# A change to a kernel

A Trainium2 kernel in Tile. Each change is traced through the code before it is run; then its result is given, and at the end why.

## The inputs

From the reference program:

~~~python
D_MODEL = 1024
BATCH = 1
SEQ = 256
DEPTH = 2
POOL_WINDOWS = (2, 4, 8, 16)
POOL_GROUPS = len(POOL_WINDOWS)
POOL_GROUP_DIM = D_MODEL // POOL_GROUPS
POOL_WIDTH = POOL_GROUPS * POOL_GROUP_DIM
ATTN_GROUPS = ((128, 1), (512, 4), (2048, 16))
HEADS_PER_GROUP = 4
N_HEADS = HEADS_PER_GROUP * len(ATTN_GROUPS)
HEAD_DIM = D_MODEL // 8
ATTN_WIDTH = N_HEADS * HEAD_DIM
ATTN_OUT = HEADS_PER_GROUP * HEAD_DIM
Q_BLOCK = 64
NEG_INF = -1e30
N_BUCKETS = 32
MAX_DISTANCE = 1024
D_FF = ((8 * D_MODEL // 3 + 255) // 256) * 256
CONV_WIDTH = 3
EPS = 1e-6
SPLITS = [int(s) for s in np.cumsum([POOL_WIDTH, ATTN_WIDTH, ATTN_WIDTH, ATTN_WIDTH, D_MODEL])]
IN_WIDTH = POOL_WIDTH + 3 * ATTN_WIDTH + 2 * D_MODEL
kernel_name = "hybrid_pool_dilated_attn_convffn_encoder"
_drawn_inputs = setup_inputs
def setup_inputs(seed: int = 0) -> dict:
    key = jax.random.key(seed)
    ks = jax.random.split(key, 16)
    f32 = jnp.float32
    def nrm(k, shape, scale):
        return jax.random.normal(k, shape, f32) * scale
    return {
        "x": nrm(ks[0], (BATCH, SEQ, D_MODEL), 1.0),
        "w_in": nrm(ks[1], (DEPTH, D_MODEL, IN_WIDTH), D_MODEL ** -0.5),
        "w_pool": nrm(ks[2], (DEPTH, POOL_GROUPS, POOL_GROUP_DIM, POOL_GROUP_DIM), POOL_GROUP_DIM ** -0.5),
        "pool_scale": 1.0 + nrm(ks[3], (DEPTH, POOL_WIDTH), 0.02),
        "w_a": nrm(ks[4], (DEPTH, POOL_WIDTH, D_MODEL), POOL_WIDTH ** -0.5),
        "w_b": nrm(ks[5], (DEPTH, ATTN_OUT, D_MODEL), ATTN_OUT ** -0.5),
        "w_o": nrm(ks[6], (DEPTH, D_MODEL, D_MODEL), D_MODEL ** -0.5),
        "norm1": 1.0 + nrm(ks[7], (DEPTH, D_MODEL), 0.02),
        "norm2": 1.0 + nrm(ks[8], (DEPTH, D_MODEL), 0.02),
        "w_up": nrm(ks[9], (DEPTH, D_MODEL, 2 * D_FF), D_MODEL ** -0.5),
        "conv_w": nrm(ks[10], (DEPTH, CONV_WIDTH, D_FF), CONV_WIDTH ** -0.5),
        "conv_b": nrm(ks[11], (DEPTH, D_FF), 0.01),
        "w_down": nrm(ks[12], (DEPTH, D_FF, D_MODEL), D_FF ** -0.5),
        "rel_bias": nrm(ks[13], (N_BUCKETS, N_HEADS), 0.2),
        "norm_f": 1.0 + nrm(ks[14], (D_MODEL,), 0.02),
    }
def setup_inputs(seed=0):
    import zlib
    import numpy as np
    out = dict(_drawn_inputs(seed))
    spreads = {}
    factors = {'pool_scale': 4.464,
     'norm1': 3.899,
     'norm2': 2.82,
     'conv_b': 8.0,
     'rel_bias': 3.55,
     'norm_f': 2.887}
    for name, (base, spread) in spreads.items():
        noise = np.random.default_rng([zlib.crc32(name.encode()), seed]).standard_normal(out[name].shape)
        drawn = base * np.exp(spread * noise) if base else spread * noise
        out[name] = __import__('jax').numpy.asarray(drawn.astype(out[name].dtype))
    for name, factor in factors.items():
        out[name] = (out[name] * factor).astype(out[name].dtype)
    return out
~~~

## The kernel

This version passes the check below. Parts that the changes do not touch are left out, as marked.

~~~python
from contextlib import ExitStack
import numpy as np
import concourse.bass as bass
import concourse.tile as tile
from concourse import mybir
from concourse._compat import with_exitstack
from concourse.masks import make_identity
F32 = mybir.dt.float32
F32R = mybir.dt.float32r
AF = mybir.ActivationFunctionType
ALU = mybir.AluOpType
AX = mybir.AxisListType
P = 128
D = 1024
S = 256
DEPTH = 2
KD = D // P
HD = 128
HPG = 4
NG = 3
NH = HPG * NG
AW = NH * HD
DFF = 2816
NF = DFF // P
EPS = 1e-6
NEG = -(2.0**100)
WINDOWS = (2, 4, 8, 16)
PAD = 8
C_Q, C_K, C_V, C_GP, C_GA = 1024, 1024 + AW, 1024 + 2 * AW, 1024 + 3 * AW, 2048 + 3 * AW
NT = 5
WARM = (5, 1)
PAIRS = (0, 1)
POOLED = {15: 0, 17: 1, 19: 2, 21: 3}
ORDER = "a0 g0 v0 a1 g1 a2 g2 a3 g3 a4 g4 r5 d0 d1 d2 d3 d4"
RING = 16
TWOS = (16, 20, 24, 28, 32, 36, 39, 43, 47, 51, 55)
VISITS = {
# ... lines 38 to 40 left out
HALVES = (slice(0, 512), slice(512, D))
SEGMENTS = (HALVES, (slice(0, 512), slice(512, 768), slice(768, D)))
def _buckets(rel):
    n = -rel
    ret = (n < 0).astype(np.int32) * 16
    n = np.abs(n)
    large = 8 + (np.log(np.maximum(n, 1) / 8) / np.log(1024 / 8) * 8).astype(np.int32)
    large = np.minimum(large, 15)
    return (ret + np.where(n < 8, n, large)).astype(np.int32)
# ... lines 50 to 62 left out
def _edge_table():
    rows = []
    for w in WINDOWS:
        h = w // 2
        left = [w / (i + h) for i in range(h)]
        right = [w / (S - i + h) for i in range(S - h + 1, S)]
        rows.append(left + right + [1.0] * (16 - w + 1))
    return np.asarray(rows, np.float32).reshape(1, 64)
class Weights:
    RAW, BUFS, LOOK = 3, 5, 3
    def __init__(self, tc, pool, idle):
        self.tc, self.nc, self.pool, self.idle = tc, tc.nc, pool, idle
        self.loads, self.pieces = [], []
        self.n_loaded, self.n_split, self.n_got = 0, 0, 0
        self.raw, self.split = {}, {}
        self.live = set()
        self.behind, self.n_behind = (), 0
        self.n_scaled, self.gains = 0, None
        self.due = 0
    def add(self, src, shape, cuts, tag=None):
        n = len(self.loads)
        self.loads.append((src, shape, tag))
        return [(n, cut, c_shape) for cut, c_shape in cuts]
    def use(self, pieces, slots=()):
        slots = list(slots) + [None] * len(pieces)
        self.pieces += [p + (slot,) for p, slot in zip(pieces, slots)]
    def load(self, upto):
        while self.n_loaded < min(upto, len(self.loads)):
            src, shape, tag = self.loads[self.n_loaded]
            name = f"raw{self.n_loaded}"
            if tag is None:
                t = self.pool.tile([P, *shape], F32, tag="raw", bufs=self.RAW, name=name)
            else:
                t = self.idle.tile([P, *shape], F32, tag=tag, name=name)
            parts = [(t[:, :, j], one) for j, one in enumerate(src)] if type(src) is tuple else [(t, src)]
            for out, one in parts:
                self.nc.sync.dma_start(out=out, in_=one)
            self.raw[self.n_loaded] = t
            self.n_loaded += 1
    def load_by(self, n):
        src, shape, tag = self.loads[self.n_loaded]
        t = self.pool.tile([P, *shape], F32, tag="raw", bufs=self.RAW, name=f"raw{self.n_loaded}")
        self.raw[self.n_loaded] = t
        self.n_loaded += 1
        step = shape[0] // n
        for c in range(0, shape[0], step):
            self.nc.sync.dma_start(out=t[:, c : c + step], in_=src[:, c : c + step])
            yield
    def queue_behind(self, insts, n):
        self.behind, self.n_behind = insts, self.n_split + n
    def _split(self, upto):
# ... lines 114 to 116 left out
        while self.n_split < len(self.pieces):
            i = self.n_split
            n, cut, shape, slot = self.pieces[i]
            if i >= upto and (slot is None or i >= max(upto, first + 2) or i >= upto + 4 or i < 4):
                break
            if slot is None and len(self.live) == self.BUFS:
                break
            self.load(n + 1)
# ... lines 125 to 132 left out
    def open_next(self):
        nc, i = self.nc, self.n_split
        n, cut, shape, slot = self.pieces[i]
        if slot is None:
            self.live.add(i)
            h, l = (
                self.pool.tile([P, *shape], F32R, tag=tag, bufs=self.BUFS, name=f"{tag}{i}")
                for tag in ("wh", "wl")
            )
        else:
            tag, part, of = (*slot, 0, 1)[:3]
            if part == 0:
                self.shared = self.idle.tile([P, of, 2, *shape], F32R, tag=tag, name=f"{tag}{i}")
# ... lines 146 to 149 left out
        if i >= self.n_scaled:
            return [(
                lambda: nc.scalar.copy(out=h, in_=src),
                lambda: nc.vector.tensor_sub(out=l, in0=src, in1=h.bitcast(F32)),
            )]
        def scaled(j):
            k = (i * shape[0] + j) % KD
            g = self.gains[:, k : k + 1]
            return (
                lambda: nc.scalar.activation(h[:, j], src[:, j], AF.Copy, scale=g),
                lambda: nc.vector.scalar_tensor_tensor(
                    out=l[:, j], in0=src[:, j], scalar=g, in1=h[:, j].bitcast(F32),
                    op0=ALU.mult, op1=ALU.subtract,
                ),
            )
        return [scaled(j) for j in range(shape[0])]
    def get(self, look=LOOK):
        i = self.n_got
        self.n_got += 1
        self._split(i + 1 + look)
        return i, self.split[i]
    def ahead(self, n):
        self._split(self.n_got + n)
    def free(self, i):
        self.live.discard(i)
@with_exitstack
def encoder(ctx, tc, x, w_in, w_pool, pool_scale, w_a, w_b, w_o, norm1, norm2, w_up, conv_w,
            conv_b, w_down, rel_bias, norm_f, onehot, edges, out):
    nc = tc.nc
    const = ctx.enter_context(tc.tile_pool(name="const", bufs=1))
    wpool = ctx.enter_context(tc.tile_pool(name="weights", bufs=1))
    big = ctx.enter_context(tc.tile_pool(name="big", bufs=1))
    sm = ctx.enter_context(tc.tile_pool(name="small", bufs=2))
    acc = ctx.enter_context(tc.tile_pool(name="acc", bufs=4, space=bass.MemoryType.PSUM))
    mmp = ctx.enter_context(tc.tile_pool(name="mmp", bufs=4, space=bass.MemoryType.PSUM))
    dram = ctx.enter_context(tc.tile_pool(name="dram", bufs=1, space=bass.MemoryType.DRAM))
    W = Weights(tc, wpool, big)
    def cols(w, c0):
        src = w[:, c0 : c0 + 256].rearrange("(k p) c -> p k c", p=P)
        return W.add(
            src, (8, 256), [((lambda t, j=j: t[:, :, j * P : (j + 1) * P]), (8, P)) for j in (0, 1)]
        )
    def rows(w, r0, n=2, c0=0, width=1024, tag=None, pieces=2):
        src = w[r0 : r0 + n * P, c0 : c0 + width].rearrange("(k p) c -> p k c", p=P)
        h = n // pieces
        return W.add(
            src, (n, width), [((lambda t, j=j: t[:, j * h : (j + 1) * h, :]), (h, width)) for j in range(pieces)],
            tag,
        )
    for l in range(DEPTH):
        for g in range(2):
            c0 = C_V + g * 512
            slots = (("m2", 0, 2), ("m2", 1, 2), ("ybig",), ("at2",)) if g == 0 else ()
            for j in range(l > 0 and g == 0, 2):
                tag = "k1" if l == 0 and g == 1 and j == 0 else None
                W.use(rows(w_in[l], j * 512, 4, c0, 512, tag), slots[2 * j : 2 * j + 2])
        if l == 0:
            W.n_scaled = len(W.pieces)
        def half_of(w, c0, half, n):
            for j in range(n):
                W.use(rows(w, j * 512, 4, c0 + half.start, 512))
# ... lines 211 to 213 left out
            half_of(w_in[l], c0, HALVES[0], 2)
        for c in PAIRS:
            q = cols(w_in[l], C_Q + c * 256)
            k = cols(w_in[l], C_K + c * 256)
            if c == 0:
                pool = W.add(
                    w_pool[l].rearrange("g (k p) c -> p (g k) c", p=P), (8, 256),
                    [((lambda t, j=j: t[:, 4 * j : 4 * j + 4, :]), (4, 256)) for j in range(2)],
                )
                q.insert(1, pool[0])
                k.insert(1, pool[1])
            W.use(q + k)
        half_of(w_in[l], C_V + 1024, HALVES[0], 2)
        for half in HALVES:
            half_of(w_in[l], C_GP, half, 2)
        for half in HALVES:
            half_of(w_a[l], 0, half, 2)
            half_of(w_in[l], C_GA, half, 2)
            half_of(w_b[l], 0, half, 1)
        for c in range(4):
            W.use(rows(w_o[l], c * 256))
        slots = (("v1",), ("ybig",), ("at2",))
        for kind, n in ORDER.split():
            n = int(n)
            if kind == "v":
                if l + 1 < DEPTH:
                    W.use(rows(w_in[l + 1], 0, 4, C_V, 512), (("m2", 0, 2), ("m2", 1, 2)))
                continue
            for j in range(2):
                if kind == "d":
                    W.use(rows(w_down[l], (4 * n + 2 * j) * P))
                elif kind == "r":
                    src = w_up[l][j * 512 : (j + 1) * 512].rearrange("(k p) c -> p k c", p=P)
                    c0 = (4 * n * P, 4 * n * P + DFF)
                    W.use(
                        W.add(
                            tuple(src[:, :, c : c + 256] for c in c0), (4, 2, 256),
                            [
                                ((lambda t, j=j: t[:, 2 * j : 2 * j + 2].rearrange("p k h c -> p k (h c)")), (2, 512))
                                for j in (0, 1)
                            ],
                        )
                    )
                else:
                    p = rows(w_up[l], j * 512, 4, (kind == "g") * DFF + 4 * n * P, 512)
                    W.use(p, slots[2 * j : 2 * j + 2] if (kind, n) == ("a", 0) else ())
        W.use(rows(w_down[l], (NF - 2) * P))
    h = const.tile([P, 2, D], F32, name="h")
    xv = x[0].rearrange("(m t) d -> m t d", t=2)
    def gain(src):
        g = sm.tile([P, 2 * D], F32, tag="gain", bufs=1, name="gain")[:, 0:D]
        nc.sync.dma_start(out=g, in_=src.partition_broadcast(P))
        return g
    ident = const.tile([P, P], F32, name="ident")
    mhalf = const.tile([P, 1], F32, name="mhalf")
    gcol = const.tile([P, KD], F32, name="gcol")
    def begin():
        rows8 = sm.tile([KD, P], F32, tag="gain", bufs=1, name="grows")
        nc.scalar.dma_start(out=rows8, in_=norm1[0].rearrange("(k p) -> k p", p=P))
        first, second = W.load_by(4), W.load_by(2)
        def part_of_x(t, n):
            nc.sync.dma_start(out=h[:, t, HALVES[n]], in_=xv[:, t, HALVES[n]])
        part_of_x(0, 0)
        next(first)
        part_of_x(1, 0)
        for _ in range(3):
            next(first)
        part_of_x(0, 1)
        part_of_x(1, 1)
        for _ in range(2):
            next(second)
        W.load(4)
        ones = sm.tile([P, P], F32, tag="s", name="ones")
        nc.vector.memset(ones, 1.0)
        make_identity(nc, ident)
        nc.vector.memset(mhalf, -0.5)
        ps = mmp.tile([P, P], F32, tag="mm", name="gain_ps")
        warm(ps, ones, WARM[0])
        nc.tensor.transpose(ps[:, 0:KD], rows8, ident[:KD, :KD])
        nc.vector.tensor_copy(gcol, ps[:, 0:KD])
        ps = mmp.tile([P, P], F32, tag="mm", name="warm_ps")
        warm(ps, ones, WARM[1])
        return lambda n: warm(ps, ones, n)
    def warm(ps, a, n):
        for _ in range(n):
            nc.tensor.matmul(ps, a, a, start=True, stop=True)
    prm = const.tile([P, DEPTH, 96], F32, name="prm")
    hps = const.tile([P, DEPTH, 8], F32, name="hps")
    edge = const.tile([P, 4, 16], F32, name="edge")
    def load_params():
        nc.sync.dma_start(out=edge.rearrange("p a b -> p (a b)"), in_=edges[0].partition_broadcast(P))
        for l in range(DEPTH):
            rowst = sm.tile([96, P], F32, tag="s", name="prow")
            nc.sync.dma_start(out=rowst[0:66, :], in_=conv_w[l].rearrange("w (f p) -> (w f) p", p=P))
            nc.sync.dma_start(out=rowst[66:88, :], in_=conv_b[l].rearrange("(f p) -> f p", p=P))
            nc.sync.dma_start(out=rowst[88:96, :], in_=pool_scale[l].rearrange("(f p) -> f p", p=P))
            pt = mmp.tile([P, 512], F32, tag="mm", name="prm_ps")
            nc.tensor.transpose(pt[:, :96], rowst, ident[:96, :96])
            nc.vector.tensor_copy(prm[:, l, :], pt[:, :96])
            nc.vector.tensor_scalar_mul(hps[:, l, :], prm[:, l, 88:96], 0.5)
    bt = const.tile([P, HPG, NT * P], F32, name="bt")
    def load_bias():
        oh = big.tile([P, NT * 256], F32, tag="ybig", name="onehot_sb")
        nc.gpsimd.memset(oh, 0.0)
        rb = sm.tile([P, P], F32, tag="s", name="rb")
        nc.gpsimd.memset(rb, 0.0)
        for r in (0, 64):
            nc.sync.dma_start(out=oh[r : r + 33, :], in_=onehot)
            for g in range(NG):
                cc = slice(32 * g, 32 * g + HPG)
                nc.sync.dma_start(out=rb[r : r + 32, cc], in_=rel_bias[:, g * HPG : (g + 1) * HPG])
        for g in range(NG):
            nc.gpsimd.memset(rb[32:33, 32 * g : 32 * g + HPG], 1.0)
        rr = big.tile([P, P], F32R, tag="xn", name="rr")
        nc.vector.tensor_copy(rr, rb)
        nc.vector.tensor_sub(
            out=rr[64:96], in0=rb[64:96], in1=rr[64:96].bitcast(F32)
        )
        ohr = big.tile([P, NT * 256], F32R, tag="m2", name="onehot_r")
        nc.scalar.copy(out=ohr, in_=oh)
        return rr, ohr
    def build_bias(rr, ohr):
        fsb = big.tile([96, NT * 256], F32, tag="q1", name="fsb")
        for c0, groups in ((0, (0, 0)), (512, (0, 1)), (1024, (2,))):
            width = 256 * len(groups)
            ps = acc.tile([P, 512], F32, tag="acc", name="f_ps")
            nc.tensor.matmul(ps[:, :width], rr, ohr[:, c0 : c0 + width], start=True, stop=True)
            for j, g in enumerate(groups):
                cc = slice(j * 256, (j + 1) * 256)
                rows = slice(32 * g, 32 * g + HPG)
                nc.vector.tensor_copy(fsb[rows, c0 + j * 256 : c0 + (j + 1) * 256], ps[rows, cc])
            yield
        fd = dram.tile([1, HPG * NT * 256], F32, name="fd")
        fv = fd[0].rearrange("(h e) -> h e", h=HPG)
        for g, cc in enumerate((slice(0, 768), slice(768, 1024), slice(1024, 1280))):
            nc.gpsimd.dma_start(out=fv[:, cc], in_=fsb[32 * g : 32 * g + HPG, cc])
        for blk, kind in enumerate((2, 0, 1, 3, 4)):
            src = bass.AP(fd.tensor, fd.offset + kind * 256, [[1, P], [NT * 256, HPG], [1, P]])
            nc.gpsimd.dma_start(out=bt[:, :, blk * P : (blk + 1) * P], in_=src)
        yield
    def bias_of(t, hh):
        b = bt[:, hh, P - 1 :] if t else bt[:, hh, 2 * P - 1 :]
        (pstep, pn), _ = b.ap
        return bass.AP(b.tensor, b.offset, [[pstep, pn], [(2, 3)[t] * P, 2], [P, 2], [-1, P]])
    class Norm:
        def __init__(self, fin, ahead=None):
            self.fin, self.ahead = fin, ahead
            self.xn = big.tile([P, 2, D], F32, tag="xn", name="xn")
            self.ss = [sm.tile([P, 4], F32, tag="ss", name="ss") for _ in range(2)]
        def add(self, t, n, cc, ps=None):
            ss = self.ss[t]
            if ps is not None:
                nc.vector.tensor_add(out=h[:, t, cc], in0=ps, in1=h[:, t, cc])
            junk = sm.tile([P, 512], F32, tag="s", name="junk")
            nc.scalar.activation(
                junk[:, 0 : cc.stop - cc.start], h[:, t, cc], AF.Square, scale=D**-0.5,
                accum_out=ss[:, n : n + 1],
            )
            if self.ahead is not None:
                nc.vector.tensor_mul(out=self.xn[:, t, cc], in0=h[:, t, cc], in1=self.ahead[:, cc])
            if n == 0:
                nc.gpsimd.tensor_scalar_add(ss[:, 3:4], ss[:, 0:1], EPS)
            else:
                nc.gpsimd.tensor_add(out=ss[:, 3:4], in0=ss[:, 3:4], in1=ss[:, n : n + 1])
            if cc.stop == D:
                r = sm.tile([P, 1], F32, tag="rstd", name="rstd")
                nc.gpsimd.tensor_tensor(out=r, in0=ss[:, 3:4], in1=mhalf, op=ALU.pow)
                return lambda: self.fin(t, r, self.xn[:, t, :])
            return None
    def to_channels(x2, psum, g):
        tag = "acc" if psum is acc else "mm"
        def fin(t, r, xn):
            for n in range(4):
                cc = slice(n * 256, (n + 1) * 256)
                nc.vector.scalar_tensor_tensor(
                    out=xn[:, cc], in0=h[:, t, cc], scalar=r[:, 0:1], in1=g[:, cc],
                    op0=ALU.mult, op1=ALU.mult,
                )
            for n in range(2):
                pt = psum.tile([P, 4, P], F32, tag=tag, name="xt_ps")
                ks = slice(4 * n, 4 * n + 4)
                for k in range(4):
                    c0 = (4 * n + k) * P
                    nc.tensor.transpose(pt[:, k, :], xn[:, c0 : c0 + P], ident)
                oh, ol = (x2[:, ks, part, t, :] for part in (0, 1))
                last = [
                    nc.scalar.copy(out=oh, in_=pt),
                    nc.vector.tensor_sub(out=ol, in0=pt, in1=oh.bitcast(F32)),
                ]
                if n == 0:
                    yield
            if t == 1:
                W.queue_behind(last, 6)
        return fin
    def store(t, r, xn):
        ov = out[0].rearrange("(m t) d -> m t d", t=2)
        nc.vector.tensor_scalar_mul(xn[:, 0:512], xn[:, 0:512], r[:, 0:1])
        nc.sync.dma_start(out=ov[:, t, 0:512], in_=xn[:, 0:512])
        nc.scalar.mul(out=xn[:, 512:], in_=xn[:, 512:], mul=r[:, 0:1])
        nc.sync.dma_start(out=ov[:, t, 512:], in_=xn[:, 512:])
        yield
    later = []
    def flush():
        while later:
            later.pop(0)()
    def chunk_mm(ps, wh, wl, xh, xl, nk):
        for k in range(nk):
            nc.tensor.matmul(ps, wh(k), xh[:, k], start=(k == 0), stop=False)
            nc.tensor.matmul(ps, wh(k), xl[:, k], start=False, stop=False)
            nc.tensor.matmul(ps, wl(k), xh[:, k], start=False, stop=(k == nk - 1))
    def two_sums(ps, wh, wl, x2, nk):
        for k in range(nk):
            nc.tensor.matmul(ps, wh(k), x2[:, k], start=(k == 0), stop=False)
        for k in range(nk):
            nc.tensor.matmul(ps[:, 1], wl(k), x2[:, k, 0], start=False, stop=(k == nk - 1))
    def proj(x2):
        i, (wh, wl) = W.get()
        flush()
        ps = mmp.tile([P, 2, S], F32, tag="mm", name="proj_ps")
        two_sums(ps, lambda k: wh[:, k, :], lambda k: wl[:, k, :], x2, KD)
        W.free(i)
        return ps[:, 0], ps[:, 1]
    def halves(a):
        return a.rearrange("p (t m) -> p t m", t=2)
    def in_order(a):
        return a.rearrange("p (m t) -> p t m", t=2)
    def add_up(out, sums):
        nc.scalar.copy(out=out, in_=sums[1])
        nc.vector.tensor_add(out=out, in0=sums[0], in1=out)
    def row_mm(ps, ah, al, wh, wl, first, last):
        nc.tensor.matmul(ps, ah, wh, start=first, stop=False)
        nc.tensor.matmul(ps, ah, wl, start=False, stop=False)
        nc.tensor.matmul(ps, al, wh, start=False, stop=last)
    def residual_mm(parts, n, done, hold=4, fill=None, ahead=0):
        ps = [[acc.tile([P, 512], F32, tag="acc", name="res_ps") for _ in range(2)] for _ in range(2)]
        def one(part, ps_, t, cc, start, stop):
            ah, al, wh, wl = part
            row_mm(ps_, ah[:, t], al[:, t], wh[:, 0, cc], wl[:, 0, cc], start, stop)
        held = []
        for k in range(n):
            ah, al = parts(k)
            i, (wh, wl) = W.get(W.LOOK + ahead * (k >= n - hold - 2))
            flush()
            part = (ah, al, wh, wl)
            if k < n - hold:
                for t in range(2):
                    for c in range(2):
                        one(part, ps[t][c], t, slice(c * 512, c * 512 + 512), k == 0, False)
                W.free(i)
            else:
                held.append((i, part))
            yield
        then, half = None, None
        for t in range(2):
            for m, cc in enumerate(SEGMENTS[t]):
                c, c0 = divmod(cc.start, 512)
                res = ps[t][c][:, c0 : c0 + cc.stop - cc.start]
                if c0:
                    nc.vector.tensor_add(out=h[:, t, cc], in0=res, in1=h[:, t, cc])
                    res = mmp.tile([P, cc.stop - cc.start], F32, tag="mm", name="res2_ps")
                for j, (i, part) in enumerate(held):
                    one(part, res, t, cc, c0 != 0 and j == 0, j == hold - 1)
                if half:
                    run(half)
                    half = None
                if then and m:
                    half = then()
                    next(half)
                    then = None
                then = done(t, m, cc, res) or then
        if half:
            run(half)
        rest = fill() if fill else None
        half = then()
        next(half)
        if rest:
            rest()
        run(half)
        for i, _ in held:
            W.free(i)
    def run(gen):
        for _ in gen:
            pass
    def keep_order(engines=("PE", "Activation", "DVE")):
        traced = nc.cur_bb.bb.instructions
        first = traced[-1]
        yield
        start = next(k for k in reversed(range(len(traced))) if traced[k] is first) + 1
        before = {}
        for i in traced[start:]:
            e = i.engine.name
            if e in engines:
                if e in before:
                    info = mybir.DependencyInfo(mybir.DependencyClass.NoSync, mybir.DependencyReason.DATA)
                    tc.add_manual_dep(i, before[e].name, info, reason="source order")
                before[e] = i
    def v_tile():
        return acc.tile([P, 512], F32, tag="acc", name="v_ps")
    def v_sum(ps, x2, t, n, piece, of=4):
        _, (wh, wl) = piece
        passes = [(0, wh, 0), (0, wl, 0), (1, wh, 0), (0, wh, 1), (0, wl, 1), (1, wh, 1)]
        for m, (part, w, j) in enumerate(passes):
            nc.tensor.matmul(
                ps, x2[:, 2 * n + j, part, t, :], w[:, j, :], start=(n + m == 0),
                stop=(n == of - 1 and m == 5),
            )
    def by_rows(x2, of, visit=None, look=W.LOOK):
        ps = [mmp.tile([P, 512], F32, tag="mm", name="rows_ps") for _ in range(2)]
        for n in range(of):
            piece = W.get(look)
            flush()
            for t in range(2):
                v_sum(ps[t], x2, t, n, piece, of)
            W.free(piece[0])
            if visit:
                visit()
        return ps
    def cross(out, in_, after=0):
        for _ in range(after):
            yield
        for i in range(4):
            for j in range(4):
                a, b = slice(32 * i, 32 * i + 32), slice(32 * j, 32 * j + 32)
                nc.sync.dma_start(out=out[b, i], in_=in_[a, j])
            yield
    def blocks_in_order(a):
        return a.rearrange("p (i r t) -> p t i r", i=4, t=2)
    def turn_rows(out, ps):
        for t in range(2):
            nc.vector.transpose(
                out=out[:, :, t].rearrange("p j c r -> p c j r"),
                in_=ps[t].rearrange("p (c j r) -> p c j r", c=4, j=4),
            )
    def blocks(out, in_):
        for i in range(4):
            for j in range(4):
                a, b = slice(32 * i, 32 * i + 32), slice(32 * j, 32 * j + 32)
                nc.vector.transpose(out=out[b, :, :, a], in_=in_[a, :, :, b])
                yield
    def two_parts(tag, name):
        return big.tile([P, KD, 2, 2, P], F32R, tag=tag, name=name)
    def begin_values_of_x():
        more = begin()
        W.gains = gcol
        raw_x = [
            big.tile([P, KD, 2, P], F32R, tag=tag, name=name) for tag, name in (("xn", "xuh"), ("q1", "xul"))
        ]
        xuh, xul = raw_x
        ss = [sm.tile([P, 4], F32, tag="ss", name="ss") for _ in range(2)]
        rs = [sm.tile([P, 1], F32, tag="rstd", name="rstd") for _ in range(2)]
        def turn_x(t, c0, n=4):
            ks = slice(c0, c0 + n)
            pt = mmp.tile([P, n, P], F32, tag="mm", name="xt_ps")
            for k in range(n):
                nc.tensor.transpose(pt[:, k, :], h[:, t, (c0 + k) * P : (c0 + k + 1) * P], ident)
            def keep():
                nc.scalar.copy(out=xuh[:, ks, t, :], in_=pt)
                nc.vector.tensor_sub(out=xul[:, ks, t, :], in0=pt, in1=xuh[:, ks, t, :].bitcast(F32))
            return keep
        def square(t, n):
            cc = HALVES[n]
            junk = sm.tile([P, 512], F32, tag="s", name="junk")
            if n == 0:
                nc.scalar.activation(
                    junk, h[:, t, cc], AF.Square, scale=D**-0.5, accum_out=ss[t][:, n : n + 1]
                )
            else:
                nc.vector.scalar_tensor_tensor(
                    out=junk, in0=h[:, t, cc], scalar=1.0 / D, in1=h[:, t, cc],
                    op0=ALU.mult, op1=ALU.mult, accum_out=ss[t][:, n : n + 1],
                )
            if n == 0:
                nc.gpsimd.tensor_scalar_add(ss[t][:, 3:4], ss[t][:, 0:1], EPS)
            else:
                nc.gpsimd.tensor_add(out=ss[t][:, 3:4], in0=ss[t][:, 3:4], in1=ss[t][:, 1:2])
                return nc.gpsimd.tensor_tensor(out=rs[t], in0=ss[t][:, 3:4], in1=mhalf, op=ALU.pow)
        def whole(n, tag):
            ks = slice(4 * n, 4 * n + 4)
            f = big.tile([P, 4, 2, P], F32, tag=tag, name="xu")
            nc.vector.tensor_add(out=f, in0=xuh[:, ks].bitcast(F32), in1=xul[:, ks].bitcast(F32))
            return f
        ps = [v_tile() for _ in range(2)]
        chunks, pieces = {}, []
        def split(k):
            if k % 2 == 0:
                pieces.append(W.n_split)
                chunks[k], chunks[k + 1] = W.open_next()
            return chunks[k]
        def product(t, k, kind):
            wh, wl = W.split[pieces[k // 2]]
            a, w = {"hh": (xuh, wh), "lh": (xul, wh), "hl": (xuh, wl)}[kind]
            first = k == 0 and kind == "hh"
            last = k == KD - 1 and kind == ("lh" if t else "hl")
            return nc.tensor.matmul(ps[t], a[:, k, t, :], w[:, k % 2, :], start=first, stop=last)
        def both(k):
            hi, lo = split(k)
            hi()
            return lo()
        def products(*steps):
            for t, k, kinds in steps:
                for kind in kinds:
                    last = product(t, k, kind)
            return last
# ... lines 617 to 656 left out
    def first_values(rs, raw_x, fs, done, pe, keep_values):
        xuh, xul = raw_x
        x2 = two_parts("x", "x2")
        rows = mmp.tile([P, 2, P], F32, tag="mm", name="r_ps")
# ... lines 661 to 663 left out
        for k in range(0, KD, 2):
            f = fs[k // 4][:, k % 4 : k % 4 + 2]
            for j in range(2):
                nc.vector.scalar_tensor_tensor(
                    out=f[:, j], in0=f[:, j], scalar=gcol[:, k + j : k + j + 1], in1=rows,
                    op0=ALU.mult, op1=ALU.mult,
                )
            oh, ol = (x2[:, k : k + 2, part] for part in (0, 1))
# ... lines 672 to 674 left out
        for g in range(2):
# ... lines 676 to 679 left out
            for t in range(2):
                for n, (_, (wh, wl)) in enumerate(held):
                    for j in range(2):
                        k = 2 * n + j
                        for m, (a, w) in enumerate(((xuh, wh), (xuh, wl), (xul, wh))):
                            nc.tensor.matmul(
                                ps[t], a[:, k, t, :], w[:, j, :], start=(k + m == 0),
                                stop=(k == KD - 1 and m == 2),
                            )
            for i, _ in held:
                W.free(i)
        return x2
    for l in range(DEPTH):
        vh = big.tile([P, 2, 512], F32R, tag="v0", name="vh")
        vl = big.tile([P, 2, 512], F32R, tag="gates", name="vl")
        v = big.tile([P, 2, 2 * 512], F32, tag="v1", name="v")
        def keep_values(t, g, ps, r=None):
            out = v[:, t, (g - 1) * 512 : g * 512] if g else vh[:, t]
            if r is None:
                nc.scalar.copy(out=out, in_=ps)
                if g == 0:
                    nc.vector.tensor_sub(out=vl[:, t], in0=ps, in1=vh[:, t].bitcast(F32))
            else:
                nc.scalar.mul(out=out, in_=ps, mul=r[t][:, 0:1])
                if g == 0:
                    nc.vector.scalar_tensor_tensor(
                        out=vl[:, t], in0=ps, scalar=r[t][:, 0:1], in1=vh[:, t].bitcast(F32),
                        op0=ALU.mult, op1=ALU.subtract,
                    )
        if l == 0:
# ... lines 710 to 725 left out
        if l == 0:
            load_params()
            with tc.issue_after(W.behind[1].ins):
                bias = build_bias(*load_bias())
        plh = big.tile([P, KD, 2, P], F32R, tag="ybig", name="plh")
        pll = big.tile([P, KD, 2, P], F32R, tag="at2", name="pll")
        pooled = {}
        def pool(gi):
            w = WINDOWS[gi]
            n, c = divmod(2 * gi, 4)
            u = sm.tile([P, 2, S + 2 * PAD], F32, tag="u", name="u")
# ... lines 737 to 743 left out
            while sh < w:
                nxt = sm.tile([P, 2, S + 2 * PAD], F32, tag="us", name="us")
# ... lines 746 to 760 left out
            pd = sm.tile([P, 2, S], F32, tag="us", name="pd")
            nc.vector.scalar_tensor_tensor(
                out=pd, in0=cur[:, :, o : o + S], scalar=1.0 / w, in1=u[:, :, PAD : PAD + S],
                op0=ALU.mult, op1=ALU.subtract,
            )
            ph, pl = plh[:, 2 * gi : 2 * gi + 2], pll[:, 2 * gi : 2 * gi + 2]
# ... lines 767 to 772 left out
        def two_sets(rows, turned, visit, each=False):
            for n in range(2):
                ps = by_rows(x2, 4, visit)
                def evict(n=n, ps=ps):
                    turn_rows(rows[:, :, n], ps)
                    if each:
                        crossing.append(cross(turned[:, :, n], rows[:, :, n]))
                    elif n:
                        crossing.append(cross(turned, rows))
                later.append(evict)
            return turned.rearrange("p i n t c r -> p n c t i r")
        def pair(tag, name, pool=big, **more):
            return pool.tile([P, 4, 2, 2, 4, 32], F32, tag=tag, name=name, **more)
        count, crossing, pooling = 0, [], []
        def early():
            nonlocal count
            count += 1
            if l == 0:
                next(bias, None)
            if crossing and next(crossing[0], "end") == "end":
                crossing.pop(0)
            if count in POOLED:
                pooling.append(pool(POOLED[count]))
            for one in pooling:
                next(one, None)
        ordered = keep_order()
        if l:
            next(ordered)
        both = big.tile([P, 2, 4, 2, 2, 4, 32], F32, tag="m2", name="u2")
        u2 = two_sets(both[:, 0], both[:, 1], early)
        if l == 0:
            next(ordered)
        qk1 = two_sets(pair("xn", "qk1_rows"), pair("q1", "qk1"), early)
        qk2 = two_sets(pair("gain", "qk2_rows", sm, bufs=1), pair("k1", "qk2"), early)
        def pool_out(po2):
            for j in range(2):
                i, (wh, wl) = W.get()
                for gg in range(2):
                    ph, pl = pooled[2 * j + gg]
                    for oc in range(2):
                        ps = acc.tile([P, 2, P], F32, tag="acc", name="pool_ps")
                        cc = slice(oc * P, (oc + 1) * P)
                        chunk_mm(
                            ps, lambda k: wh[:, 2 * gg + k, cc], lambda k: wl[:, 2 * gg + k, cc], ph, pl, 2
                        )
                        c = 4 * j + 2 * gg + oc
                        def evict(c=c, ps=ps):
                            sc = hps[:, l, c : c + 1]
                            nc.scalar.activation(po2[:, c, 0], ps, AF.Copy, scale=sc)
                            nc.vector.scalar_tensor_tensor(
                                out=po2[:, c, 1], in0=ps, scalar=sc, in1=po2[:, c, 0].bitcast(F32),
                                op0=ALU.mult, op1=ALU.subtract,
                            )
                        later.append(evict)
# ... lines 827 to 829 left out
        qh = big.tile([P, HPG, 2, P], F32R, tag="q0", name="qh")
        kh = big.tile([P, HPG, 2, P], F32R, tag="k0", name="kh")
        probs, sums, ptiles, split = {}, {}, {}, {}
        def score(hh, t):
            if t == 0:
                probs[hh] = sm.tile([P, 2, 512], F32, tag="s", name="probs")
                sums[hh] = [sm.tile([P, 2], F32, tag=tag, name=tag) for tag in ("nm", "z", "rz")]
            ps = acc.tile([P, 512], F32, tag="acc", name="s_ps")
# ... lines 838 to 847 left out
            def evict():
                s = probs[hh][:, t]
                nc.vector.tensor_add(
                    out=s.rearrange("p (a b c) -> p a b c", a=2, b=2),
                    in0=ps.rearrange("p (a b c) -> p a b c", a=2, b=2), in1=bias_of(t, hh),
                )
                nc.vector.tensor_reduce(
                    out=sums[hh][0][:, t : t + 1], in_=s, axis=AX.X, op=ALU.max, negate=True
                )
            later.append(evict)
        def expo(hh):
            nm, z, _ = sums[hh]
            for t in range(2):
                p, one = probs[hh][:, t], slice(t, t + 1)
                nc.scalar.activation(p, p, AF.Exp, bias=nm[:, one], accum_out=z[:, one])
        def norm(hh):
            _, z, rz = sums[hh]
            nc.vector.reciprocal(rz, z)
            for t in range(2):
                p = probs[hh][:, t]
                nc.vector.tensor_scalar(
                    out=p, in0=p, scalar1=rz[:, t : t + 1], scalar2=0.5, op0=ALU.mult, op1=ALU.mult
                )
        def turn(hh):
            pair, e = divmod(hh, 2)
            if e == 0:
                if pair:
                    rows = big.tile([P, 4, 2, 2, 4, 32], F32, tag="k1", name="rows")
                else:
                    rows = sm.tile([P, 4, 2, 2, 4, 32], F32, tag="gain", bufs=1, name="rows")
                pt = big.tile([P, 4, 2, 2, 4, 32], F32, tag=("ybig", "xn")[pair], name="pt")
# ... lines 879 to 886 left out
        def parts(hh):
            pair, e = divmod(hh, 2)
            pt = ptiles[pair][1][:, :, e].rearrange("p i t c r -> p c t i r")
            pth = sm.tile([P, 2, 2, P], F32R, tag="us", name="pth")
            ptl = sm.tile([P, 2, 2, P], F32R, tag="us", name="ptl")
            for c in range(2):
                hi, lo = (a[:, c].rearrange("p t (i r) -> p t i r", i=4) for a in (pth, ptl))
                nc.scalar.copy(out=hi, in_=pt[:, c])
                def rest(lo=lo, hi=hi, c=c):
                    nc.vector.tensor_sub(out=lo, in0=pt[:, c], in1=hi.bitcast(F32))
                later.append(rest)
            split[hh] = pth, ptl, pt[:, 2:4]
        def weigh(hh):
            pth, ptl, pt = split.pop(hh)
            ps = acc.tile([P, 2, P], F32, tag="acc", name="o_ps")
# ... lines 902 to 905 left out
            for g in (1, 2):
                hd = (g - 1) * HPG + hh
                for t in range(2):
                    nc.tensor.matmul(
                        ps[:, t, :], v[:, t, hd * P : (hd + 1) * P], pt[:, g - 1, t, :],
                        start=False, stop=(g == 2 and t == 1),
                    )
            if not at2:
                at2.append(big.tile([P, HPG, 2, 2, P], F32R, tag="at2", name="at2"))
            oh, ol = at2[0][:, hh, 0], at2[0][:, hh, 1]
            def evict():
                nc.scalar.copy(out=oh, in_=ps)
                nc.vector.tensor_sub(out=ol, in0=ps, in1=oh.bitcast(F32))
# ... lines 919 to 923 left out
        for hh, at in enumerate(VISITS["score"]):
# ... lines 925 to 927 left out
        def scaled_queries():
            q = big.tile([P, HPG, 2, P], F32, tag="at2", name="q")
            free = qk1.rearrange("p n c t i r -> p i n t c r")[:, :, 0].rearrange("p h t c r -> p h t (c r)")
            for qk, a in ((qk1, q), (qk2, free)):
                for hh in range(HPG):
                    o = a[:, hh].rearrange("p t (i r) -> p t i r", i=4)
                    nc.scalar.mul(out=o, in_=qk[:, 0, hh], mul=HD**-0.5)
                    yield
                keys.append((a, qk[:, 1]))
        at2 = []
        def step():
            if crossing and next(crossing[0], "end") == "end":
                crossing.pop(0)
            for f, *at in visits.pop(0):
                f(*at)
        qkl = big.tile([P, 2, HPG, 2, P], F32R, tag="xn", name="qkl")
# ... lines 944 to 947 left out
        for c in PAIRS:
            for n in range(4):
# ... lines 950 to 955 left out
                def evict(hi=hi, lo=lo, hd=hd, scale=scale, src=src, rest=rest):
                    nc.scalar.mul(out=hi[:, hd], in_=src, mul=scale)
                    nc.vector.scalar_tensor_tensor(
                        out=lo[:, hd], in0=src, scalar=scale, in1=hi[:, hd].bitcast(F32),
                        op0=ALU.mult, op1=ALU.subtract,
                    )
                    nc.vector.scalar_tensor_tensor(
                        out=lo[:, hd], in0=rest, scalar=scale, in1=lo[:, hd].bitcast(F32),
                        op0=ALU.mult, op1=ALU.add,
                    )
                later.append(evict)
                if 4 * c + n < 6:
                    early()
                if c:
                    for _ in range(4):
                        next(scaling, None)
                if 4 * c + n >= 6:
                    step()
        run(scaling)
        ps = by_rows(x2, 4, step)
        def keep(ps=ps):
            for t in range(2):
                keep_values(t, 2, ps[t])
        later.append(keep)
        pa = []
        def tanh_of(cc, ps):
            if not pa:
                pa.append(big.tile([P, 2, D], F32, tag="q1", name="pa"))
            for t in range(2):
                nc.scalar.activation(pa[0][:, t, cc], ps[t], AF.Tanh, scale=0.5)
        for n, cc in enumerate(HALVES):
            ps = by_rows(x2, 4, step)
            later.append(lambda cc=cc, ps=ps: tanh_of(cc, ps))
        def merged(n, cc, visit):
            th = {}
            def by_branch(ps):
                for t in range(2):
                    p = pa[0][:, t, cc]
                    nc.vector.scalar_tensor_tensor(
                        out=p, in0=p, scalar=1.0, in1=ps[t], op0=ALU.add, op1=ALU.mult
                    )
            def gates(ps):
                th[0] = big.tile([P, 2, 512], F32, tag=("q0", "k0")[n], name="th")
                for t in range(2):
                    nc.scalar.activation(th[0][:, t], ps[t], AF.Tanh, scale=0.5)
            def together(ps):
                for t in range(2):
                    p = th[0][:, t]
                    nc.vector.scalar_tensor_tensor(
                        out=p, in0=p, scalar=1.0, in1=ps[t], op0=ALU.add, op1=ALU.mult
                    )
                    nc.vector.tensor_add(out=p, in0=p, in1=pa[0][:, t, cc])
            for a, of, what in ((po2, 4, by_branch), (x2, 4, gates), (at2, 2, together)):
                if a is x2 and n:
                    two = big.tile([P, 2, KD, 2, P], F32R, tag="m2", name="m2")
                    m2.extend((two[:, 0], two[:, 1]))
                ps = by_rows(a[0] if a is at2 else a, of, visit)
                later.append(lambda what=what, ps=ps: what(ps))
            return th
        def keep_merged(c0, t, m):
            hi, lo = (a[:, c0 : c0 + 4, t] for a in m2)
            if len(m.ap) == 4:
                hi, lo = (a.rearrange("p c (i r) -> p c i r", i=4) for a in (hi, lo))
            nc.scalar.copy(out=hi, in_=m)
            nc.vector.tensor_sub(out=lo, in0=m, in1=hi.bitcast(F32))
        m2 = []
        th = merged(0, HALVES[0], step)
        assert not any(visits) and not crossing
        next(ordered, None)
        g2 = gain(norm2[l])
        way = big.tile([P, 2, 4, 2, 4, 32], F32, tag="k1", name="way")
        def turn_half(th=th):
            nc.vector.transpose(
                out=way[:, 0].rearrange("p j t c r -> p (t c) j r"),
                in_=th[0].rearrange("p t (c j r) -> p (t c) j r", c=4, j=4),
            )
        later.append(turn_half)
        def first_half():
            yield from cross(way[:, 1], way[:, 0])
            for _ in range(2):
                yield
            for t in range(2):
                yield
                keep_merged(0, t, way[:, 1, :, t].rearrange("p i c r -> p c i r"))
        first = first_half()
        th = merged(1, HALVES[1], lambda: next(first, None))
        x2 = two_parts("x", "x2")
        norm = Norm(to_channels(x2, acc, g2))
        entry = []
        def begin_mlp():
            ps, held = v_tile(), [W.get() for _ in range(4)]
            for n in range(3):
                v_sum(ps, x2, 0, n, held[n])
            entry.extend((held, ps))
            return lambda: v_sum(ps, x2, 0, 3, held[3])
        out_mm = residual_mm(lambda k: (m2[0][:, k], m2[1][:, k]), KD, norm.add, fill=begin_mlp)
        for t in range(2):
            next(out_mm)
            pt = mmp.tile([P, 4, P], F32, tag="mm", name="mt_ps")
# ... lines 1055 to 1059 left out
        acth, actl = (
            [
                big.tile([P, n, 2, P], F32R, tag=tag, name=f"act{tag}")
# ... lines 1063 to 1068 left out
        def turn_up(kind, n, ps):
            if kind != "g":
                pair[:] = (
                    big.tile([P, 4, 2, 2, 4, 32], F32, tag=tags[n % 2], name=name)
                    for tags, name in ((("at2", "ybig"), "up_rows"), (("xn", "v1"), "up_turned"))
                )
            rows, out = (a[:, :, int(kind == "g")] for a in pair)
# ... lines 1076 to 1081 left out
        def rows_of(f):
            n, c = divmod(f, 4)
            return (turned["r", n][:, j + c] if n == 5 else turned[k, n][:, c] for k, j in (("a", 0), ("g", 2)))
        def two_up(f):
            a = sm.tile([P, 2, S], F32, tag="u", name="a")
            yg = sm.tile([P, 4, S], F32, tag="s", name="yg")
            for j in range(2):
# ... lines 1089 to 1091 left out
                nc.scalar.copy(out=blocks_in_order(aj), in_=av)
                nc.scalar.activation(y, aj, AF.Identity, bias=b, scale=w1)
                nc.vector.scalar_tensor_tensor(
                    out=y[:, 1:], in0=aj[:, : S - 1], scalar=w0, in1=y[:, 1:], op0=ALU.mult, op1=ALU.add
                )
                nc.vector.scalar_tensor_tensor(
                    out=y[:, : S - 1], in0=aj[:, 1:], scalar=w2, in1=y[:, : S - 1],
                    op0=ALU.mult, op1=ALU.add,
                )
            yield
            c = float(np.sqrt(2.0 / np.pi))
            y, g = yg[:, 0:2], yg[:, 2:4]
            y2 = sm.tile([P, 2, S], F32, tag="us", name="y2")
            nc.scalar.activation(y2, y, AF.Square, scale=float(np.sqrt(0.044715)))
            nc.vector.scalar_tensor_tensor(
                out=y2, in0=y2, scalar=1.0, in1=y, op0=ALU.add, op1=ALU.mult
            )
            yield
            nc.scalar.activation(y2, y2, AF.Tanh, scale=c)
            nc.vector.scalar_tensor_tensor(
                out=y2, in0=y2, scalar=1.0, in1=y, op0=ALU.add, op1=ALU.mult
            )
            for j in range(2):
# ... lines 1115 to 1124 left out
            nc.vector.scalar_tensor_tensor(
                out=al, in0=g, scalar=0.5, in1=ah.bitcast(F32), op0=ALU.mult, op1=ALU.subtract
            )
            for j in range(2):
# ... lines 1129 to 1132 left out
        def begin_values():
            ps, held = v_tile(), late["pieces"] + [W.get() for _ in range(2)]
            for n in range(3):
                v_sum(ps, x2, 0, n, held[n])
            begun.extend((held, ps))
            return lambda: v_sum(ps, x2, 0, 3, held[3])
        down = residual_mm(
            lambda k: acts[k], NF, lambda *a: late["norm"].add(*a),
            fill=begin_values if l + 1 < DEPTH else None, ahead=3,
        )
        count, twos, open_two = 0, [], []
        def unit():
            nonlocal count
            count += 1
            if crossing and next(crossing[0], "end") == "end":
                crossing.pop(0)
            if count in TWOS:
                open_two.append(two_up(2 * len(twos)))
                twos.append(count)
            for two in open_two:
                next(two, None)
        ordered = keep_order()
        next(ordered)
        for kind, n in ORDER.split():
# ... lines 1157 to 1165 left out
            if (kind, n) == ("a", "0"):
                held, ps = entry
                ps = [ps, v_tile()]
                for k in range(4):
                    W.ahead(k + 1)
                    v_sum(ps[1], x2, 1, k, held[k])
                    unit()
# ... lines 1173 to 1177 left out
            turn_up(kind, n, ps)
        next(ordered, None)
        assert 2 * len(twos) == NF and not crossing
        if l + 1 < DEPTH:
            x2 = two_parts("x", "x2")
# ... lines 1183 to 1186 left out
_INS = ['x', 'w_in', 'w_pool', 'pool_scale', 'w_a', 'w_b', 'w_o', 'norm1', 'norm2', 'w_up', 'conv_w',
        'conv_b', 'w_down', 'rel_bias', 'norm_f']
_OUTS = [((1, S, D), 'float32')]
def kernel(**inputs):
# ... lines 1191 to 1197 left out
    for name, a in given.items():
        arrays[f"in_{name}_dram"] = a
        args.append(
            nc.dram_tensor(f"in_{name}_dram", a.shape, mybir.dt.from_np(a.dtype), kind="ExternalInput").ap()
        )
    for i, (shape, dtype) in enumerate(_OUTS):
        dt = mybir.dt.from_np(np.dtype(dtype))
        args.append(nc.dram_tensor(f"out_{i}_dram", shape, dt, kind="ExternalOutput").ap())
# ... lines 1206 to 1211 left out
~~~

## The check

Each version is built for the chip and then run in the instruction-level simulator with its race detector on. The run must end, and the outputs must be finite and agree with the reference within bounds. A version can fail by a data race, a semaphore race, a deadlock, NaN or inf, wrong values, a read of memory that it has not written, or a refusal by the build. The simulator fills memory that was never written with NaN and refuses most reads of bytes that still belong to an earlier tile. Tile gives a tile its slot at its first write; tiles of one tag take their slots in the order in which the code first writes them, while other ready work may be reordered; a deadlock over slots is found when the kernel is built. The race detector takes semaphore waits and drains, with what follows from them, as order. Queue order serves between TensorE's matmuls and transposes, except in the row-tile case below; on another engine it does not order a compute instruction's write after an earlier compute instruction's read, whatever the distance. It also counts as data races, when nothing orders them, two engines on one PSUM bank and 32-partition quadrant, reads included; two matmuls from different row tiles of one tiling mode into one bank and quadrant; and two Pool instructions in which different Q7 cores both read or both write the same 16 partitions, the cores being counted from each operand's start partition. A wait on an engine's compute instruction covers its earlier compute instructions. Most reads of SBUF or PSUM bytes last written under another tensor's name are refused, padding included.

## Change 1, to the kernel above

~~~diff
--- before.py
+++ after.py
@@ -371,6 +371,8 @@
             )
             if self.ahead is not None:
                 nc.vector.tensor_mul(out=self.xn[:, t, cc], in0=h[:, t, cc], in1=self.ahead[:, cc])
+            if cc.stop == D and self.ahead is not None:
+                return lambda: self.fin(t, self.by_root(ss, n), self.xn[:, t, :])
             if n == 0:
                 nc.gpsimd.tensor_scalar_add(ss[:, 3:4], ss[:, 0:1], EPS)
             else:
@@ -380,6 +382,19 @@
                 nc.gpsimd.tensor_tensor(out=r, in0=ss[:, 3:4], in1=mhalf, op=ALU.pow)
                 return lambda: self.fin(t, r, self.xn[:, t, :])
             return None
+        def by_root(self, ss, n):
+            r = sm.tile([P, 4], F32, tag="ss", name="r")
+            nc.scalar.activation(r[:, 0:1], ss[:, n : n + 1], AF.Sqrt, bias=ss[:, 3:4])
+            nc.vector.tensor_add(out=r[:, 1:2], in0=ss[:, 3:4], in1=ss[:, n : n + 1])
+            nc.vector.reciprocal(r[:, 2:3], r[:, 0:1])
+            nc.vector.scalar_tensor_tensor(
+                out=r[:, 3:4], in0=r[:, 2:3], scalar=r[:, 2:3], in1=r[:, 1:2], op0=ALU.mult, op1=ALU.mult
+            )
+            nc.vector.tensor_scalar(
+                out=r[:, 3:4], in0=r[:, 3:4], scalar1=-0.5, scalar2=1.5, op0=ALU.mult, op1=ALU.add
+            )
+            nc.vector.tensor_mul(out=r[:, 1:2], in0=r[:, 2:3], in1=r[:, 3:4])
+            return r[:, 1:2]
     def to_channels(x2, psum, g):
         tag = "acc" if psum is acc else "mm"
         def fin(t, r, xn):
~~~

### Trace

**Step 1. The diff in order.**
- Hunk 1, in `Norm.add`: when `cc.stop == D and self.ahead is not None`, it returns a lambda before the Pool add and the Pool `pow`. The lambda calls `self.by_root(ss, n)`, then `self.fin`.
- Hunk 2 adds `by_root`: a tile `r`, `[P, 4]` F32, pool `sm`, tag `"ss"`, no `bufs`. One ScalarE `Sqrt` writes column 0. VectorE writes columns 1, 2, 3, 3 and 1. It returns `r[:, 1:2]`. No PSUM and no explicit semaphore is touched.

**Step 2. Which norms take the new path?** The lines that build the final norm (1183 to 1186) are left out. The printed `store` multiplies `xn` by `r`, and the only printed writer of `self.xn` before a `fin` is `nc.vector.tensor_mul(out=self.xn[:, t, cc], ... in1=self.ahead[:, cc])`. `to_channels` writes `xn` itself, while `store` does not. A norm ending in `store` therefore needs `ahead`, and the new branch runs there for both values of `t`. The printed `Norm(to_channels(x2, acc, g2))` has `ahead=None` and keeps the `pow` path.

**Step 3. Is the arithmetic right?** For t = 0, `SEGMENTS[0]` is `HALVES`. At n = 0 the Pool writes `ss[:, 3:4] = ss0 + EPS`. At n = 1 the branch returns with column 1 holding the second sum of squares.
For t = 1 there are three segments. n = 1 adds column 1 into column 3, and n = 2 returns.
- The activation computes `Sqrt(1 * ss_n + ss3)`, the root of the full mean square plus EPS.
- Column 1 holds the same argument, call it a. Column 2 holds y = 1/root.
- Column 3 becomes (y·y)·a, then 1.5 − 0.5·y²·a. The last multiply gives y times that, which is one Newton step for a^(−1/2).

The Trainium skill's page on ScalarE activation LUTs warns that sqrt's table is loose, and the Newton step squares that small error away. The values are sound if they are ever computed.

**Step 4. Are the operands legal?** The bias `ss[:, 3:4]` is a `[P, 1]` SBUF column, and `scalar=r[:, 2:3]` is likewise `[P, 1]`. All operands start at partition 0, so no quadrant question arises. `store` slices `r[:, 0:1]` from a `[P, 1]` view, which is within bounds. Every column of `r` is written before it is read: 0 by the activation, 1 by the add, 2 by the reciprocal, 3 by the multiply. Nothing here is refused.

**Step 5. The slots of tag "ss".** `sm` is `tc.tile_pool(name="small", bufs=2)`, and neither `Norm.__init__` nor `by_root` passes `bufs`. The tag has two slots. The norm declares `self.ss = [sm.tile([P, 4], F32, tag="ss", name="ss") for _ in range(2)]`, which already makes two tiles. The question is whether both are held when `r` is first written.

**Step 6. Running `residual_mm` by hand with `done = norm.add`.**
- t = 0, m = 0: `add` writes `ss[0]` by `accum_out`. This is its first write, so it takes one slot (A).
- t = 0, m = 1: `add` writes column 1 of `ss[0]` and returns the lambda. `then` is set. `by_root` has not run, because the lambda's arguments are evaluated only on the call.
- t = 1, m = 0: `if then and m` is false since m is 0. `add(1, 0, ...)` writes `ss[1]` for the first time, taking slot B. It returns None, so `then` stays.
- t = 1, m = 1: `half = then()` calls `by_root(ss[0], 1)`. Its first instruction is `nc.scalar.activation(r[:, 0:1], ss[:, n : n + 1], AF.Sqrt, bias=ss[:, 3:4])`, the first write of `r`, which needs a third slot of a two-slot tag.

**Step 7. Can slot A come free for this `r`?** The tile `ss[0]` is released only after all its accessors. Two of them are in `by_root` itself: the `Sqrt` that reads columns n and 3, and `tensor_add(out=r[:, 1:2], in0=ss[:, 3:4], in1=ss[:, n : n + 1])`. The `Sqrt` cannot be placed until `r` has a slot, and `ss[0]` cannot be given up until the `Sqrt` and the add have read it. Slot A waits on itself.

**Step 8. Can slot B come free instead, by reordering?** The remaining accessors of `ss[1]` are the adds for m = 1 and m = 2, then the reads in its own `by_root(ss[1], 2)`, called by the last `half = then()`. Those reads sit in a `Sqrt` and an add that write a second `r` of the same tag. Tiles of one tag are first written in code order, so that second `r` comes after the first. Even if the scheduler moved the m = 1 and m = 2 adds forward, `ss[1]` would stay held. Slot B waits on the second `r`, which waits on the first. The cycle closes for both slots.

**Step 9. Could the two `ss` tiles be fewer when it matters?** Both indices of `self.ss` have been written by the call in step 6, and both are read later. Older tiles of the tag, from earlier norms and `begin_values_of_x`, can free slots only for `ss[0]` and `ss[1]`; the tag still has two in all. The old code put `r` under tag `"rstd"`, a separate pair of slots, so the wait is new.

**Step 10. Remaining places.** The skipped Pool ops leave no separate wait behind, since Tile generates the waits. ScalarE's `Sqrt` and the VectorE add both read `ss[:, 3:4]` after the Pool write, ordered by Tile's tracking. The tag's size does not grow: `[P, 4]` matches the other tiles, so space is unchanged.

**Step 11. Weighing.** Arithmetic, legality and initialisation close. The slot cycle of steps 6 to 8 rests on printed lines and holds on every schedule: two held tiles, each needing a read by an instruction that must first obtain a third. Such a deadlock over slots is found when the kernel is built, ahead of any run. The forecast is a deadlock at the final norm's first `by_root`.

Verdict before the run: it deadlocks (chance of passing: 3 in 100).

### Result

The version deadlocked.

~~~text
DeadlockException: Deadlock detected!
Tile r_7447 (needed by I-7449, InstTensorTensor from kernel.py::388) is waiting for a slot of tag 'ss' of pool 'small' (bufs=2); all of that tag's slots are held by ss_7383, ss_7384.
If the tiles on a line above must be live at the same time, raise bufs= for their tag or give some of them another tag.
  line 1221, in kernel: with tile.TileContext(nc) as tc:
~~~

## Trying a fix

Steps 6 to 8 found this. ss_7383 and ss_7384 are the final norm's two ss tiles; r_7447 is by_root's first r, and line 388's tensor_add (I-7449) also writes it. The tag "rstd", which the old r used, supplies a slot outside the cycle.

~~~diff
--- before.py
+++ after.py
@@ -384,5 +384,5 @@
             return None
         def by_root(self, ss, n):
-            r = sm.tile([P, 4], F32, tag="ss", name="r")
+            r = sm.tile([P, 4], F32, tag="rstd", name="r")
             nc.scalar.activation(r[:, 0:1], ss[:, n : n + 1], AF.Sqrt, bias=ss[:, 3:4])
             nc.vector.tensor_add(out=r[:, 1:2], in0=ss[:, 3:4], in1=ss[:, n : n + 1])
~~~

The two ss tiles keep their slots while by_root reads them, and the final norm's two r tiles fit the two slots of "rstd", as before the change. Earlier rstd tiles end with their norms. The tag grows from 4 to 16 bytes a partition in each slot, at most 24 bytes in all and perhaps nothing after padding. The main remaining risk is a fault hidden behind the deadlock, in the Sqrt or the Newton step; the arithmetic gives no sign of one. Chance of passing: 92 in 100.

The patched version passed the check.

The run confirms that the move to "rstd" removes the slot cycle, and that the square root and the Newton step agree with the reference within bounds in the simulator; the patched version was not run on a chip. The patch cures the fault for the check and keeps the whole change. The run shows no byte count, so the growth of the tag stays arithmetic. No other printed place needs mending.

## Why change 1 failed

A tile takes its slot at its first write, and Tile frees a slot only after the last use of the tile in it. A tile can therefore never be placed when every slot of its tag is held by a tile that its own writer, or the writer of a later tile of the tag, must still read. Here the first `r`'s writers read `ss[0]`, and the second `r`'s writers read `ss[1]`. Before the change the old `r` had its separate tag, so its writer, the Pool `pow`, could read `ss[:, 3:4]` and let the norm's tile go.

On a chip. The build stops while the instructions are being ordered, so no program exists and nothing reaches a chip.

The trace in hindsight. Steps 6 to 8 decided it and hold.

One sentence of step 2 is false as written: `store` does write `xn`, but only by scaling in place what is already there, so it still needs `ahead` to have filled it and the step's conclusion stands. Step 6 calls the `Sqrt` the first write of `r`, which holds in code order; the instruction named as waiting is the `tensor_add` that step 7 also lists.

Step 2 inferred from `store` that the final norm has `ahead`, because its construction is left out; the `r` in the message comes from `by_root`, so that branch was taken. The message names no norm, so that it is the final one remains inferred. The Newton arithmetic of step 3 was not run in the failing version; the patched version passed with those lines unchanged.

To carry over. When a change adds a tile under an existing tag, count the tiles of that tag still to be read at its first write; if they hold every slot, and each still has a use that must itself write the new tile or can only come after the new tile or a later tile of the tag is placed, the slots form a cycle.
